# A change to a kernel

A Trainium2 kernel in Tile. Each change is traced through the code before it is run; then its result is given, and at the end why.

## The inputs

From the reference program:

~~~python
D_MODEL = 1024
BATCH = 1
SEQ = 1024
DEPTH = 1
PLE_DIM = 256
EXPAND = 2
D_MIX = EXPAND * D_MODEL
D_HGRN = D_MIX // 2
D_FOX = D_MIX - D_HGRN
HGRN_HEAD_DIM = 128
HGRN_HEADS = D_HGRN // HGRN_HEAD_DIM
FOX_HEAD_DIM = 64
FOX_HEADS = D_FOX // FOX_HEAD_DIM
HGRN_CHUNK = 32
FOX_BLOCK = 128
NORM_EPS = 1e-6
D_IN = 4 * D_HGRN + 4 * D_FOX + FOX_HEADS
SPLIT_POINTS = tuple(D_HGRN * j for j in range(1, 5)) + tuple(4 * D_HGRN + D_FOX * j for j in range(1, 5))
DEPTH_2 = 2
GRID_W = 64
CTX_LEN = 256
N_MIXERS = 2
HEAD_DIM = 64
N_HEADS = D_MODEL // HEAD_DIM
A_KV_HEADS = 4
A_GROUPS = N_HEADS // A_KV_HEADS
A_WINDOW = 128
A_BLOCK = 128
A_INNER = N_HEADS * HEAD_DIM
A_KV_DIM = A_KV_HEADS * HEAD_DIM
A_IN_DIM = 2 * A_INNER + 2 * A_KV_DIM
B_KH_MAX = 8
B_KW = 16
B_QW = 16
B_REG_W = 2 * B_KW
B_INNER = N_HEADS * HEAD_DIM
B_IN_DIM = 4 * B_INNER
ROPE_BASE = 10000.0
LN_EPS = 1e-5
NEG_INF = -1e30
DEEPNORM_ALPHA = (2.0 * DEPTH_2) ** 0.25
N_LAYERS_B = DEPTH_2 // 2
def setup_inputs(seed=0):
    out = dict(first_inputs(seed))
    for name, value in second_inputs(seed + 1).items():
        if name != "x":
            out[name + "_2"] = value
    return out
def setup_inputs(seed=0):
    import zlib
    import numpy as np
    out = dict(_drawn_inputs(seed))
    spreads = {}
    factors = {'b_ada_2': 8.0, 'a_sink_2': 45.56, 'b_rel_bias_2': 4.457, 'ctx_2': 2.828}
    for name, (base, spread) in spreads.items():
        noise = np.random.default_rng([zlib.crc32(name.encode()), seed]).standard_normal(out[name].shape)
        drawn = base * np.exp(spread * noise) if base else spread * noise
        out[name] = __import__('jax').numpy.asarray(drawn.astype(out[name].dtype))
    for name, factor in factors.items():
        out[name] = (out[name] * factor).astype(out[name].dtype)
    return out
~~~

## The kernel

This version passes the check below. Parts that the changes do not touch are left out, as marked.

~~~python
from contextlib import ExitStack
import numpy as np
import concourse.bass as bass
import concourse.tile as tile
from concourse import mybir
from concourse.masks import make_identity
F32 = mybir.dt.float32
F32R = mybir.dt.float32r
BF16 = mybir.dt.bfloat16
I32 = mybir.dt.int32
U32 = mybir.dt.uint32
AF = mybir.ActivationFunctionType
# ... lines 13 to 16 left out
P = 128
BIG = 3.0e38
# ... lines 19 to 21 left out
class Item:
    __slots__ = ("cost", "fn", "w")
    def __init__(self, cost, fn, w=None):
        self.cost, self.fn, self.w = cost, fn, w
def merge(main, fill, span=1.0):
    tm = max(1.0, sum(x.cost for x in main) * span)
    tf = sum(x.cost for x in fill)
    out, i, done, acc = [], 0, 0.0, 0.0
    for it in main:
        while i < len(fill) and done + 0.5 * fill[i].cost <= tf * min(1.0, acc / tm):
            out.append(fill[i])
            done += fill[i].cost
            i += 1
        out.append(it)
        acc += it.cost
    return out + fill[i:]
def mix(items, extra, first=2, step=3):
    out = list(items)
    for x, it in enumerate(extra):
        out.insert(min(first + x * (step + 1), len(out)), it)
    return out
class Kern:
    def __init__(self, tc, ctx, a, out):
        self.tc, self.nc, self.a, self.out = tc, tc.nc, a, out
        nc = self.nc
        self.const = ctx.enter_context(tc.tile_pool(name="const", bufs=1))
        self.wp = ctx.enter_context(tc.tile_pool(name="w", bufs=2))
# ... lines 49 to 55 stand in the diff
                      ("vh_d", [1024, 1024]), ("vx_d", [1024, 1024]),
                      ("gate_d", [4, 1024]), ("h_d", [1024, 1024]), ("y2_d", [8, P, 1280]), ("h2_d", [1024, 1024]),
                      ("hc2_d", [256, 1024]), ("v_d", [1280, 1024]), ("y3_d", [8, P, 1024]),
                      ("rp_d", [16, 23, 64]), ("t_d", [16, 3, 16, 736])):
            setattr(self, n, self.dram.tile(sh, F32, name=n, tag=n))
    def run(self, items):
        ws = [it.w for it in items if isinstance(it.w, tuple)]
# ... lines 63 to 65 left out
        def load_to(k, must=False):
            nonlocal n_load
            while n_load <= min(k, len(ws) - 1):
                src, c0, ncol, k0, nk = ws[n_load][:5]
# ... lines 70 to 73 left out
                raw = self.wp.tile([P, nk, ncol], F32, name="raw", tag="raw", bufs=RAW_BUFS)
                self.nc.sync.dma_start(
                    out=raw, in_=src[k0 * P:(k0 + nk) * P, c0:c0 + ncol].rearrange("(k p) c -> p k c", p=P))
                W[n_load] = raw
                n_load += 1
        def hi_to(k):
            nonlocal n_hi
            while n_hi <= min(k, n_load - 1):
# ... lines 82 to 87 left out
        def split_to(k):
            nonlocal n_split
            hi_to(k)
            while n_split <= min(k, n_load - 1):
                if ws[n_split][5] == "split":
                    raw, hi = W[n_split]
                    lo = self.wp.tile(list(raw.shape), F32R, name="wlo", tag="wlo")
                    self.split_lo(raw, hi, lo)
# ... lines 96 to 106 stand in the diff
            load_to(idx, idx)
            load_to(idx + 1, idx)
            split_to(idx)
            hold = len(it.w) > 6 and it.w[6] == "hold"
            if not hold:
                hi_to(idx + 1)
                if it.cost > 1400:
                    split_to(idx + 1)
            it.fn(W.pop(idx))
# ... lines 116 to 119 left out
    def bank(self, tag, shape):
        return self.ps.tile(shape, F32, name=tag, tag=tag, bufs=self.BANKS[tag])
    def drip(self, n=99):
# ... lines 123 to 128 stand in the diff
        i1 = pool.tile([P, n], I32, name=tag + "i", tag=tag + "i")
        V = nc.vector
        ops = [lambda: V.tensor_scalar(out=m, in0=x, scalar1=mean, scalar2=eps, op0=ALU.mult, op1=ALU.add),
               lambda: V.tensor_scalar(out=i1, in0=m.bitcast(I32), scalar1=1, scalar2=None,
                                       op0=ALU.logical_shift_right),
               lambda: V.tensor_scalar(out=y.bitcast(I32), in0=i1, scalar1=-1.0, scalar2=float(0x5F3759DF),
                                       op0=ALU.mult, op1=ALU.add)]
        for _ in range(3):
            ops += [lambda: V.tensor_tensor(out=w, in0=y, in1=y, op=ALU.mult),
                    lambda: V.scalar_tensor_tensor(out=w, in0=w, scalar=-0.5, in1=m, op0=ALU.mult, op1=ALU.mult),
                    lambda: V.scalar_tensor_tensor(out=y, in0=w, scalar=1.5, in1=y, op0=ALU.add, op1=ALU.mult)]
        self.drops += ops
        if not later:
# ... lines 142 to 146 left out
    def split_hi(self, x, hi, eng="pool"):
        if eng == "pool":
            self.nc.gpsimd.tensor_scalar(out=hi, in0=x, scalar1=1.0, scalar2=0.0, op0=ALU.mult, op1=ALU.add)
# ... lines 150 to 158 left out
    def mm3(self, ps, pairs, first=True, last=True):
# ... lines 160 to 166 left out
        return [[self.up.tile(list(shape), F32R, name=f"u{p}{q}", tag=f"u{p}{q}") for q in range(4)] for p in "hl"]
    def ctx_u(self, pool):
        return [pool.tile([P, 8, 256], F32R, name=f"uc{p}", tag=f"uc{p}") for p in "hl"]
# ... lines 170 to 173 left out
    def proj(self, src, c0, chunks, evac, tag="pz"):
        st = {}
        out = []
        for ci, (t0, n) in enumerate(chunks):
            for part in range(4):
                def fn(w=None, ci=ci, t0=t0, n=n, part=part):
# ... lines 180 to 191 left out
    def stream(self, src, c0, nk, xT, toks, consume, alloc=None):
        st = {}
        out = []
        for k0 in range(0, nk, 2):
            for x, t in enumerate(toks):
                def fn(w=None, k0=k0, x=x, t=t):
# ... lines 198 to 215 left out
    def phase_f(self):
# ... lines 217 to 219 left out
        (sb, s1, sm), close = self.pools(("fs", 2), ("fc", 1), ("fm", 2))
        nw = s1.tile([P, 8], F32, name="nw", tag="nw")
# ... lines 222 to 232 left out
        def norm(ts):
            ss = sm.tile([P, 4], F32, name="ss", tag="ss")
            for j, t in enumerate(ts):
                sq = s1.tile([P, 1024], BF16, name="sq", tag="sq", bufs=2)
                nc.scalar.activation(out=sq, in_=xs[t], func=AF.Square, accum_out=ss[:, j:j + 1])
            n = len(ts)
            r = self.rsqrt(sm, ss[:, 0:n], n, 1.0 / 1024, 1e-6, f"n{n}r")
            for j, t in enumerate(ts):
                x = xs[t]
                if j % 2 == 0:
                    nc.vector.tensor_scalar_mul(out=x, in0=x, scalar1=r[:, j:j + 1])
                else:
                    nc.scalar.activation(out=x, in_=x, func=AF.Copy, scale=r[:, j:j + 1])
# ... lines 246 to 259 left out
        def f_head(h):
            pend = []
# ... lines 262 to 266 left out
            def post():
# ... lines 268 to 270 left out
                for pz, e, t0 in pend:
                    lf = sb.tile([P, 512], F32, name="lf", tag=f"lf{t0}")
                    kk = sb.tile([P, 512], F32, name="kk", tag=f"kk{t0}")
# ... lines 274 to 318 left out
        def values(c0, dst, th, ch):
            def consume(t, acc):
                vs = sb.tile([P, 512], F32, name="vs", tag="vs")
# ... lines 322 to 342 left out
        items = [Item(0, start), Item(0, lambda: norm((0, 1))), Item(0, None, "next"),
                 Item(0, lambda: norm((2, 3))), Item(0, lambda: load_x((4, 5, 6, 7)))]
        items += [Item(436, lambda k=k: transp(0, k)) for k in range(8)]
        items += vals[0][:2] + [Item(0, lambda: norm((4, 5, 6, 7))), Item(0, load_small)]
        items += merge(vals[0][2:], [Item(436, lambda k=k: transp(1, k)) for k in range(8)], 0.8)
        items.append(Item(0, lower))
# ... lines 349 to 354 left out
        for part in order:
# ... lines 356 to 359 left out
            post = nxt
            if part is order[0]:
# ... lines 362 to 368 stand in the diff
        w_in = a["w_in"][0]
        d = {}
        def start():
            (sb, s1), d["close"] = self.pools(("hs", 2), ("h1", 1))
# ... lines 373 to 384 left out
            at, kl = [], []
            for i in range(2):
                at.append(s1.tile([P, 4, P], F32, name="at", tag=f"at{i}"))
                kl.append({64: s1.tile([P, 4, 64], F32, name="kl64", tag=f"kl64_{i}")})
                for h in (32, 16, 8, 4, 2):
                    kl[i][h] = s1.tile([P, 512], F32, name=f"kl{h}", tag=f"kl{h}_{i}")
# ... lines 391 to 400 left out
                t = d["sb"].tile([P, 4, 192], F32, name="qq", tag=f"qq{t0}")
# ... lines 402 to 407 left out
                t = d["sb"].tile([P, 512], F32, name="sg", tag=f"sg{t0}")
# ... lines 409 to 427 left out
        for i, (g, n) in enumerate(seq):
# ... lines 429 to 439 left out
            def fn(g=g, n=n, todo=tuple(todo), extra=tuple(extra)):
# ... lines 441 to 450 left out
            main[slot].append(Item(costs[n], fn))
        items = [Item(0, start), Item(0, lambda: load_v(0)), Item(0, groups[0]["load"])]
# ... lines 453 to 455 left out
        items.append(Item(0, lambda: clear(1)))
        for h in range(8):
# ... lines 458 to 461 left out
                    ada.insert(3 * x, Item(0, lambda: self.drip(4)))
                main[h][-1:-1] = ada
# ... lines 464 to 470 stand in the diff
        h, hf = divmod(g, 2)
        sl = slice(hf * 512, (hf + 1) * 512)
        s = d["g"][g] if "g" in d and g in d["g"] else {}
        c4 = lambda t: t.rearrange("p (c t) -> p c t", c=4)
        def load():
            sb = d["sb"]
            for n, src in (("lf", self.lf_d), ("kk", self.kk_d)):
                s[n] = sb.tile([P, 512], F32, name=n, tag=n)
                nc.sync.dma_start(out=s[n], in_=src[h, :, sl])
        def prep_st():
            sb = d["sb"]
            s["b128"] = sb.tile([P, 512], F32, name="b128", tag="b128", bufs=1)
            s["b32"] = sb.tile([P, 512], F32, name="b32", tag="b32", bufs=1)
            for c in (P, 32):
                nc.vector.tensor_tensor_scan(out=s[f"b{c}"], data0=d["rs"][c], data1=s["lf"], initial=0.0,
                                             op0=ALU.mult, op1=ALU.add)
            b4 = c4(s["b128"])
            ke = s["ke"] = sb.tile([P, 4, P], F32, name="ke", tag="ke", bufs=1)
            nc.vector.tensor_tensor(out=ke, in0=b4[:, :, 127:128].to_broadcast([P, 4, P]), in1=b4, op=ALU.subtract)
            nc.scalar.activation(out=ke, in_=ke, func=AF.Exp)
            nc.gpsimd.tensor_tensor(out=ke, in0=ke, in1=c4(s["kk"]), op=ALU.mult)
        def prep_level(lv):
            sb = d["sb"]
            kl = d["kl"][g % 2]
# ... lines 495 to 543 left out
            Ss = d["sb"].tile([P, 4, P], F32, name="Ss", tag="Ss")
# ... lines 545 to 555 left out
        def level(lv):
            kl, at = d["kl"][g % 2], d["at"][g % 2]
# ... lines 558 to 588 left out
        def out():
# ... lines 590 to 599 left out
            sq = sb.tile([P, 4, P], BF16, name="sq", tag="sq", bufs=1)
# ... lines 601 to 603 left out
            on = s["on"] = sb.tile([P, 4, P], F32, name="on", tag="on", bufs=1)
            def scale():
                for c in range(4):
                    nc.scalar.activation(out=on[:, c, :], in_=o[:, c, :], func=AF.Copy, scale=r[:, c:c + 1])
            self.drops.append(scale)
        def out_t():
            ot = self.bank("tr", [P, 4, P])
            for c in range(4):
                nc.tensor.transpose(ot[:, c, :], s["on"][:, c, :], self.ident)
            y = d["sb"].tile([P, 512], F32, name="y", tag="y")
            nc.vector.scalar_tensor_tensor(out=y, in0=ot.rearrange("p c t -> p (c t)"), scalar=d["gnh"][:, h:h + 1],
                                           in1=d["sg"][g], op0=ALU.mult, op1=ALU.mult)
            nc.sync.dma_start(out=self.y_d[h, :, sl], in_=y)
            s.clear()
        prep = {"ST1": prep_st, "L1": prep_l1}
        pe = {"ST1": st1, "ST2": st2, "L1": level1, "O": out, "OT": out_t}
        for lv in (64, 32, 16, 8, 4, 2):
# ... lines 621 to 648 stand in the diff
    def soft(self, sb, L, parts, init, extra=0):
        nc = self.nc
        m = sb.tile([P, 2], F32, name="m", tag="m", bufs=4)
        n = 0
        for i, (S, b, w) in enumerate(parts):
            nc.vector.tensor_tensor_reduce(out=L[:, n:n + w], in0=S, in1=b, scale=-1.0, scalar=init,
                                           op0=ALU.add, op1=ALU.min, accum_out=m[:, i:i + 1])
            init = m[:, i:i + 1]
            n += w
# ... lines 658 to 674 stand in the diff
            tr = self.bank("tr", [P, 4, P])
            for k in range(c):
                nc.tensor.transpose(tr[:, k, :], Ls[i][:, (k0 + k) * P:(k0 + k + 1) * P], self.ident)
            nc.scalar.activation(out=pTs[i][:, k0:k0 + c, :], in_=tr[:, 0:c, :], func=AF.Copy)
            if k0 + c == u["nk"]:
                Ls.pop(i)
        def pv(p):
            a, b = units[2 * p], units[2 * p + 1]
            ov = a["out"]()
            for x in range(a["nk"]):
                for e, u in enumerate((a, b)):
                    nc.tensor.matmul(out=ov[64 * e:64 * e + 64], lhsT=u["vs"](x), rhs=pTs[2 * p + e][:, x, :],
                                     start=(x == 0), stop=(x == a["nk"] - 1))
            pTs.pop(2 * p)
            pTs.pop(2 * p + 1)
            if finish[p]:
                finish[p]()
        for s in range(n + 3):
            items = segs[min(s, n - 1) // seg]
            if 0 <= s - 2 < n:
                for k0 in range(0, units[s - 2]["nk"], 4):
# ... lines 696 to 699 left out
            if s >= 4 and s % 2 == 0 or s == n + 2:
# ... lines 701 to 703 left out
                if p * 2 + 1 < n:
                    items.append(Item(276 * units[2 * p]["nk"], lambda p=p: pv(p)))
        return segs
    def phase_x(self):
# ... lines 708 to 712 left out
        def start():
            (sb, s1), d["close"] = self.pools(("xs", 2), ("x1", 1))
# ... lines 715 to 719 left out
        def load(j):
            sb = d["sb"]
            d["V"][j] = sb.tile([P, 8, P], F32, name="V", tag="V")
            nc.sync.dma_start(out=d["V"][j], in_=self.vx_d[:, j * P:(j + 1) * P].rearrange("(t p) c -> p t c", p=P))
            d["fb"][j] = [sb.tile([P, 1024], F32, name=f"fb{i}", tag=f"fb{i}") for i in range(2)]
# ... lines 725 to 744 stand in the diff
                t = d["sb"].tile([P, 512], F32, name="sg", tag="sg", bufs=3)
                self.silu_gate(pz, t)
                d["sg"][j, t0 // 512] = t
            return evac
        def unit(j, qb, i):
            nk = qb + 1
            hf, qq = divmod(qb, 4)
            def score():
                kh, kl = d["k"][j]
                fb = d["fb"][j][i]
                st = d["q"][j, hf][i][:, qq * P:(qq + 1) * P]
                parts = []
                for c0 in range(0, nk * P, 512):
                    n = min(512, nk * P - c0)
                    last = c0 + n == nk * P
                    S = self.bank("S", [P, 512])
                    self.scores(S[:, 0:n], st, (kh[i][:, c0:c0 + n], kl[i][:, c0:c0 + n]), not last)
                    if last:
# ... lines 763 to 770 stand in the diff
                return d["ov"][:, qq, :]
            return {"score": score, "nk": nk, "width": 8, "out": out, "cost": 110 * nk + 120,
                    "vs": lambda x: d["V"][j][:, x, 64 * i:64 * i + 64]}
        def finish(j, hf):
            def fn():
                y = d["sg"][j, hf]
                nc.vector.scalar_tensor_tensor(out=y, in0=d["ov"].rearrange("p c t -> p (c t)"), scalar=0.5,
                                               in1=d["sg"][j, hf], op0=ALU.mult, op1=ALU.mult)
                nc.sync.dma_start(out=self.y_d[8 + j, :, hf * 512:(hf + 1) * 512], in_=y)
                if j == 7:
                    self.y_done.add(hf)
            return fn
        half = CHUNKS[:2]
        rhalf = half[::-1]
        items = [Item(0, None, "next"), Item(0, start), Item(0, lambda: load(0))]
# ... lines 786 to 788 left out
        units, fin = [], []
        for j in range(8):
            for qb in (7, 6, 5, 4, 3, 2, 1, 0):
                units += [unit(j, qb, i) for i in range(2)]
                fin.append(finish(j, qb // 4) if qb % 4 == 0 else None)
        for j, main in enumerate(self.attend(units, fin, 16)):
            fill = self.proj(w_in, 7168 + j * P, rhalf, g_evac(j)) if j else []
            if j < 7:
                fill += self.proj(w_in, 5120 + (j + 1) * P, half, k_evac(j + 1))
                fill.append(Item(0, lambda j=j: load(j + 1)))
# ... lines 799 to 802 left out
                items += merge(main, fill, 0.95)
            else:
# ... lines 805 to 811 stand in the diff
        def fn(raw, g):
            if g == 0:
                self.Y[th] = [[None] * 4, [None] * 4]
            if g % 2 == 0:
                for p in range(2):
                    self.Y[th][p][g // 2] = self.up.tile([P, 4, 512], F32R, name=f"u{'hl'[p]}{g // 2}",
                                                     tag=f"u{'hl'[p]}{g // 2}")
            s = slice(g % 2 * 2, g % 2 * 2 + 2)
            self.split(raw, *(self.Y[th][p][g // 2][:, s, :] for p in range(2)), "act")
        return [Item(1, lambda raw, g=g: fn(raw, g), (src, th * 512, 512, 2 * g, 2, "raw",
                                                      lambda g=g: g < 7 or th in self.y_done))
                for g in range(8)]
    def ada_setup(self):
        nc, a, cp = self.nc, self.a, self.const
        self.mod = [cp.tile([P, 24, 2], F32, name=f"mod{l}", tag=f"mod{l}") for l in range(2)]
# ... lines 827 to 875 left out
        tmp = sb.tile([P, n], F32, name="tmp", tag="tmp", bufs=2)
# ... lines 877 to 880 left out
    def mod_items(self, l, r, hs, t0, pool):
        nc = self.nc
        def fn(k):
# ... lines 884 to 890 left out
    def phase_o(self):
        nc, a = self.nc, self.a
        d = {}
        def start():
# ... lines 895 to 900 left out
            d["fn"] = s1.tile([P, 1024], F32, name="fn", tag="fn")
# ... lines 902 to 904 left out
            pr = d["sb"].tile([P, 4, 256], F32, name="pr", tag="pr", bufs=1)
# ... lines 906 to 914 left out
        def w_out(th, ch):
# ... lines 916 to 921 left out
            it = self.stream(a["w_out"][0], ch * 512, 16,
# ... lines 923 to 934 left out
        def gate(th, ch):
            gs = {}
            def consume(t, acc):
                g = gs[t] = d["sb"].tile([P, 512], F32, name="g", tag="g", bufs=4)
                nc.scalar.activation(out=g, in_=acc, func=AF.Tanh, scale=0.5)
            it = self.stream(a["w_ple_gate"][0], ch * 512, 8,
# ... lines 941 to 953 left out
        def norm(th):
            st = {}
            def square(t):
                sb = d["sb"]
                if t == 0:
                    st["ss"] = sb.tile([P, 4], F32, name="ss", tag="ss")
                sq = sb.tile([P, 1024], BF16, name="sq", tag="sq", bufs=1)
                nc.scalar.activation(out=sq, in_=d["h1"][th][t], func=AF.Square, accum_out=st["ss"][:, t:t + 1])
            def root(x):
                if x == 0:
                    st["r"] = self.rsqrt(d["sb"], st["ss"], 4, 1.0 / 1024, 1e-6, "or", True)
                self.drip(2 if x < 5 else 99)
            def scale(t):
                h = d["h1"][th][t]
                nc.vector.scalar_tensor_tensor(out=h, in0=h, scalar=st["r"][:, t:t + 1], in1=d["fn"], op0=ALU.mult,
                                               op1=ALU.mult)
                r0 = th * 512 + t * P
                nc.sync.dma_start(out=self.h_d[r0:r0 + P, :], in_=h)
            return [Item(1, lambda t=t: square(t)) for t in range(4)] + [Item(1, lambda x=x: root(x))
                                                                        for x in range(6)] + [
                Item(1, lambda t=t: scale(t)) for t in range(4)]
        def new_u():
            self.U = self.new_u()
        def mod(th):
            return self.mod_items(0, 0, lambda: d["h1"][th], th * 512, lambda: d["sb"])
# ... lines 979 to 984 left out
        items = [Item(0, start), Item(0, lambda: load_p(1))]
        o11, y0 = w_out(1, 1), self.load_y(0)
# ... lines 987 to 991 left out
        items += merge(w_out(0, 1), t_h(1) + [Item(0, lambda: load_p(0))], 0.6)
        items += s10 + s11[:4] + [p10] + s11[4:] + [Item(0, new_u)]
# ... lines 994 to 1000 stand in the diff
        d = {"q": {}, "k": {}, "sg": {}}
        def start():
            (uc,), d["close_u"] = self.pools(("auc", 1),)
            self.UC = self.ctx_u(uc)
            (s1, sb), d["close"] = self.pools(("a1", 1), ("as", 2))
            self.asb = d["sb"] = sb
            for n, src, w in (("cos", a["c_cos"], 1024), ("sin", a["c_sin"], 1024), ("wm", a["c_win"], 384),
                              ("sk", a["a_sink_2"].to_broadcast([P, 16]), 16)):
                d[n] = s1.tile([P, w], F32, name=n, tag=n)
                nc.sync.dma_start(out=d[n], in_=src)
            zr = s1.tile([P, 1], F32, name="zr", tag="zr")
            nc.vector.memset(zr, 0.0)
            d["zr"] = zr.to_broadcast([P, 256])
            nc.vector.tensor_scalar_mul(out=d["sk"], in0=d["sk"], scalar1=-1.0)
        def ctx_mod(k0):
            def fn(raw):
# ... lines 1017 to 1023 left out
        def values(toks):
            st = {}
            def fn(x, w=None):
# ... lines 1027 to 1037 left out
                if y:
                    nc.scalar.activation(out=self.VA[:, t - 1:t + 1, :],
                                         in_=st["pz"].rearrange("p (t c) -> p t c", t=2), func=AF.Copy)
            out = [Item(0, lambda w: fn(0, w), (w_in, 1280, 256, 0, 4, "split")),
                   Item(2600, lambda w: fn(0, w), (w_in, 1280, 256, 4, 4, "split", "hold"))]
            return out + [Item(2600, lambda x=x: fn(x)) for x in range(1, len(toks))]
        def rope(pz, t0):
            sb = d["sb"]
            t1 = sb.tile([P, 512], F32, name="t1", tag="t1", bufs=1)
            t2 = sb.tile([P, 512], F32, name="t2", tag="t2", bufs=1)
            nc.vector.tensor_tensor(out=t1, in0=pz, in1=d["cos"][:, t0:t0 + 512], op=ALU.mult)
            nc.vector.stream_shuffle(out=t2, in_=pz, mask=[(i + 16) % 32 for i in range(32)])
# ... lines 1050 to 1068 stand in the diff
                t = d["sb"].tile([P, n], F32, name="sg", tag="sg", bufs=3)
                self.silu_gate(pz, t)
                d["sg"][i, t0] = t
            return evac
        def unit(i, qb, e):
            kv = i // 2
            win = [k for k in (qb - 1, qb, qb + 1) if 0 <= k < 8] if qb < 8 else []
            nw = len(win) * P
            kbs = win + [8, 9]
            hd = 2 * i + e
            def score():
                k = [d["k"][kv // 2][p][kv % 2] for p in range(2)]
                st = d["q"][i, qb // 4][e][:, qb % 4 * P:(qb % 4 + 1) * P]
                parts = []
                if nw:
                    S = self.bank("S", [P, nw])
                    c0 = win[0] * P
                    self.scores(S, st, [x[:, c0:c0 + nw] for x in k])
                    moff = (win[0] - (qb - 1)) * P
                    parts.append((S, d["wm"][:, moff:moff + nw], nw))
                S = self.bank("S", [P, 256])
# ... lines 1090 to 1099 stand in the diff
                    d["ov"] = self.bank("ov", [P, 4, P])
                return d["ov"][:, qq, :]
            return {"score": score, "nk": len(kbs), "width": 5, "out": out, "cost": 120 * len(kbs),
                    "vs": lambda x: self.VA[:, kbs[x], kv * 64:kv * 64 + 64]}
        def finish(i, t0, n):
            def fn():
                y = d["sg"][i, t0]
                nc.vector.scalar_tensor_tensor(out=y, in0=d["ov"][:, 0:n // P, :].rearrange("p c t -> p (c t)"),
                                               scalar=0.5, in1=d["sg"][i, t0], op0=ALU.mult, op1=ALU.mult)
                nc.sync.dma_start(out=self.y2_d[i, :, t0:t0 + n], in_=y)
                if i == 7:
                    self.y_done.add(("a", t0))
            return fn
        vals = values((4, 5, 6, 7))
        items = merge(vals, norm, 0.8) + mod1 + close_o + [Item(0, start)]
# ... lines 1115 to 1118 left out
        units, fin = [], []
        for i in range(8):
            for qb in range(10):
                units += [unit(i, qb, e) for e in range(2)]
                fin.append(finish(i, (qb // 4) * 512, 512 if qb < 8 else 256) if qb in (3, 7, 9) else None)
        for i, main in enumerate(self.attend(units, fin, 20)):
# ... lines 1125 to 1131 left out
            if i < 7:
                items += merge(main, fill, 0.95)
            else:
# ... lines 1135 to 1141 stand in the diff
        sl = slice(ch * 512, (ch + 1) * 512)
        tm = sb.tile([P, 512], F32, name="tm", tag="tm")
        nc.vector.tensor_tensor(out=tm, in0=acc, in1=gate[:, sl], op=ALU.mult)
        nc.vector.scalar_tensor_tensor(out=h[:, sl], in0=h[:, sl], scalar=ALPHA, in1=tm, op0=ALU.mult, op1=ALU.add)
# ... lines 1146 to 1183 left out
    def phase_ln0(self):
# ... lines 1185 to 1202 left out
        def load_y(g):
            c0, nt = G[g][:2]
            n = nt * P
            def fn(raw, kg):
                if kg == 0:
                    d["y"][g] = [[], []]
                    for p in range(2):
                        for q in range(2):
                            t = f"u{'hl'[p]}{q}" if g == 0 else f"y{p}{q}"
                            d["y"][g][p].append((self.up if g == 0 else d["s1"]).tile(
                                [P, 4, 512], F32R, name=t, tag=t))
                x = kg % 2 * 2
                yh, yl = (d["y"][g][p][kg // 2][:, x:x + 2, 0:n] for p in range(2))
                self.split(raw, yh, yl, "act")
            return [Item(1, lambda raw, kg=kg: fn(raw, kg),
                         (y2, c0, n, 2 * kg, 2, "raw", lambda: ("a", c0) in self.y_done)) for kg in range(4)]
# ... lines 1219 to 1229 left out
        def norm(g):
            c0, nt, res, dst, gr = G[g]
            def store(t, h):
                if dst is not None:
                    r0 = c0 + t * P
                    nc.sync.dma_start(out=dst[r0:r0 + P, :], in_=h)
            return self.ln_norm(lambda: (d["sb"], d["h"][g], d["lg"], d["lb"]), store)(nt)
# ... lines 1237 to 1241 left out
        def mod(g):
            return self.mod_items(1, G[g][4], lambda: d["h"][g], G[g][0], lambda: d["sb"])
        items = [Item(0, start)] + loads(0) + merge(out(0, 0), load_y(1)) + out(0, 1)
        o10, o11 = out(1, 0), out(1, 1)
        items += loads(1) + merge(o10, norm(0) + [Item(1, new_u)]) + merge(o11, mod(0) + load_y(2))
# ... lines 1247 to 1253 stand in the diff
        w_in = a["b_w_in_2"][0]
        CS = (0, 8, 24, 32)
        CT = (0, 1, 1, 2)
        d = {"q": {}, "k": {}, "sg": {}, "V": {}, "bt": {}}
        def start():
            (s1, sb), d["close"] = self.pools(("b1", 1), ("bs", 2))
# ... lines 1260 to 1264 left out
            zr = s1.tile([P, 1], F32, name="zr", tag="zr")
            nc.vector.memset(zr, 0.0)
            d["zr"] = zr.to_broadcast([P, 256])
        def values(toks, ch):
            def consume(t, acc):
                vs = self.lsb.tile([P, 512], F32, name="vs", tag="tm")
                nc.scalar.activation(out=vs, in_=acc, func=AF.Copy)
                nc.sync.dma_start(out=self.v_d[t * P:(t + 1) * P, ch * 512:(ch + 1) * 512], in_=vs)
            return self.stream(w_in, 2048 + ch * 512, 8, lambda k, t: self.ucols(k, t * P, P), toks, consume)
        def load_v(i):
            src = self.v_d[0:1024, i * P:(i + 1) * P].rearrange("(r c) d -> r c d", c=64)
            def load(x):
# ... lines 1277 to 1282 left out
                else:
                    rc, c = divmod(x, 4)
                    nc.sync.dma_start(out=V[:, x, :], in_=src[4 * rc:4 * rc + 4, CS[c]:CS[c] + 32, :])
            return [Item(1, lambda x=x: load(x)) for x in range(17)]
# ... lines 1287 to 1303 stand in the diff
                t = d["sb"].tile([P, 512], F32, name="sg", tag="sg", bufs=2)
                self.silu_gate(pz, t)
                d["sg"][i, t0 // 512] = t
            return evac
        def bias(i, rg, e, ct):
            b = d["sb"].tile([P, 384], F32, name="bt", tag=f"bt{e}")
            o = ((2 * i + e) * 3 + ct) * 16 * 736 + (4 - 4 * rg) * 32
# ... lines 1311 to 1313 left out
            nc.gpsimd.tensor_tensor(out=bv, in0=bv, op=ALU.add,
                                    in1=d["mr"][:, rg, :].rearrange("p (r o) -> p r o", o=1).to_broadcast([P, 12, 32]))
            nc.gpsimd.tensor_tensor(out=bv, in0=bv, op=ALU.add,
                                    in1=d["mc"][:, ct, :].rearrange("p (o c) -> p o c", o=1).to_broadcast([P, 12, 32]))
            d["bt"][i, rg, e, ct] = b
        order = [(i, rg, ct, e) for i in range(8) for rg in range(2) for ct in range(3) for e in range(2)]
        def unit(i, rg, cb, e):
            ct = CT[cb]
            def score():
                x = order.index((i, rg, ct, e))
                for y in order[x:x + 3]:
                    key = (y[0], y[1], y[3], y[2])
                    if key not in d["bt"]:
                        bias(*key)
                k = [d["k"][i][p][e] for p in range(2)]
                st = d["q"][i, rg][e][:, cb, :]
                S1 = self.bank("S", [P, 384])
                self.scores(S1.rearrange("p (r c) -> p r c", c=32), st,
                            [x[:, 0:1024].rearrange("p (r c) -> p r c", c=64)
                             [:, 4 * rg:4 * rg + 12, CS[cb]:CS[cb] + 32] for x in k])
# ... lines 1334 to 1341 stand in the diff
                return d["ov"][:, cb, :]
            vt = [(rg + x) * 4 + cb for x in range(3)] + [16, 17]
            return {"score": score, "nk": 5, "width": 5, "out": out, "cost": 600,
                    "vs": lambda x: d["V"][i][:, vt[x], 64 * e:64 * e + 64]}
        def finish(i, rg):
            def fn():
                y = sg = d["sg"][i, rg]
                for q in range(8):
                    nc.vector.scalar_tensor_tensor(
                        out=y[:, q * 64:(q + 1) * 64].rearrange("p (b c) -> p b c", b=4),
                        in0=d["ov"][:, :, (7 - q) * 16:(8 - q) * 16], scalar=0.5,
                        in1=sg[:, q * 64:(q + 1) * 64].rearrange("p (b c) -> p b c", b=4), op0=ALU.mult,
                        op1=ALU.mult)
                nc.sync.dma_start(out=self.y3_d[i, :, rg * 512:(rg + 1) * 512], in_=y)
                if i == 7:
                    self.y_done.add(("b", rg))
            return fn
        half = CHUNKS[:2]
        items = merge(values(range(0, 4), 0), mod1) + merge(values(range(0, 4), 1), norm2 + mod2)
# ... lines 1361 to 1365 left out
        units, fin = [], []
        for i in range(8):
            for rg in range(2):
                for cb in range(4):
                    units += [unit(i, rg, cb, e) for e in range(2)]
                    fin.append(finish(i, rg) if cb == 3 else None)
        for i, main in enumerate(self.attend(units, fin, 16)):
            fill = self.proj(w_in, 3072 + i * P, half, g_evac(i)) if i else []
            if i < 7:
                fill += self.proj(w_in, 1024 + (i + 1) * P, CHUNKS, k_evac(i + 1))
                fill += self.proj(w_in, (i + 1) * P, half, q_evac(i + 1))
                for x, it in enumerate(load_v(i + 1)):
                    fill.insert(4 + 2 * x, it)
            if i < 7:
# ... lines 1380 to 1386 stand in the diff
        d = {}
        def start():
            (sb, s1), d["close"] = self.pools(("ls1", 2), ("l11", 1))
            d.update(sb=sb, s1=s1, y={}, h={})
# ... lines 1391 to 1399 left out
        def load_h(t):
            d["h"][t] = d["sb"].tile([P, 1024], F32, name="h", tag="h", bufs=3)
# ... lines 1402 to 1414 left out
        def norm(t):
            return self.ln_norm(lambda: (d["sb"], [d["h"][t]], d["lg"], d["lb"]), lambda _, h: store(t, h))(1)
        wload = [Item(0, new_w)]
        for ch in range(2):
            for k0 in range(0, 8, 2):
                wload.append(Item(0, lambda raw, ch=ch, k0=k0: keep(raw, ch, k0), (wsrc, ch * 512, 512, k0, 2, "raw")))
        items = [Item(0, start), Item(0, lambda: load_h(0))]
        prev = []
        for t in range(8):
            if t < 7:
                items.append(Item(0, lambda t=t: load_h(t + 1)))
            items.append(Item(1400, lambda y, t=t: first(t, y),
                              (y3, t * P, P, 0, 8, "split", lambda t=t: ("b", t // 4) in self.y_done)))
            items += prev
# ... lines 1429 to 1435 stand in the diff
            o, norm_o, mod_o, close_o = self.phase_o()
            y_a, ln, mod1, norm2, mod2, close_l, close_u = self.phase_ln0()
            items += o + self.phase_a(norm_o, mod_o, close_o, y_a)
            wload, ln1 = self.phase_ln1()
            items += ln + self.phase_b(mod1, norm2, mod2, close_l, close_u, wload) + ln1
            self.run(items)
def consts():
# ... lines 1443 to 1448 left out
    for i, h in enumerate((32, 16, 8, 4, 2, 1)):
# ... lines 1450 to 1497 left out
~~~

## The check

Each version is built for the chip and then run in the instruction-level simulator with its race detector on. The run must end, and the outputs must be finite and agree with the reference within bounds. A version can fail by a data race, a semaphore race, a deadlock, NaN or inf, wrong values, a read of memory that it has not written, or a refusal by the build. The simulator fills memory that was never written with NaN and refuses most reads of bytes that still belong to an earlier tile. Tile gives a tile its slot at its first write; tiles of one tag take their slots in the order in which the code first writes them, while other ready work may be reordered; a deadlock over slots is found when the kernel is built.

## Change 1, to the kernel above

~~~diff
--- before.py
+++ after.py
@@ -49,7 +49,7 @@
         self.up = ctx.enter_context(tc.tile_pool(name="u", bufs=1))
         self.ps = ctx.enter_context(tc.tile_pool(name="ps", bufs=1, space=PSUM))
         self.dram = ctx.enter_context(tc.tile_pool(name="dram", bufs=1, space=DRAM))
-        self.drops = []
+        self.drops, self.later = [], []
         self.ident = self.const.tile([P, P], F32, name="ident", tag="ident")
         make_identity(nc, self.ident)
         for n, sh in (("lf_d", [8, P, 1024]), ("kk_d", [8, P, 1024]), ("fsum", [16, 1024]), ("y_d", [16, P, 1024]),
@@ -96,11 +96,12 @@
                     W[n_split] = (hi, lo)
                 n_split += 1
         for it in items:
+            self.tick(it)
             if it.w == "next":
                 load_to(idx + 2)
                 split_to(idx + 1)
                 continue
-            if it.w is None:
+            if it.w in (None, "flush"):
                 it.fn()
                 continue
             idx += 1
@@ -123,6 +124,14 @@
         while self.drops and n:
             self.drops.pop(0)()
             n -= 1
+    def after(self, n, fn):
+        self.later.append([n, fn])
+    def tick(self, it):
+        flush = it.w == "flush"
+        for x in self.later:
+            x[0] -= it.cost > 100
+        while self.later and (flush or self.later[0][0] <= 0):
+            self.later.pop(0)[1]()
     def rsqrt(self, pool, x, n, mean, eps, tag, later=False):
         nc = self.nc
         m, y, w = (pool.tile([P, n], F32, name=tag + c, tag=tag + c) for c in "myw")
@@ -362,7 +371,7 @@
                 items += [Item(0, fox_setup), Item(0, bias_pad)]
             if part is order[4]:
                 items.append(Item(0, self.ada_setup))
-        items.append(Item(0, close))
+        items.append(Item(0, close, "flush"))
         return items
     def phase_h(self):
         nc, a = self.nc, self.a
@@ -464,7 +473,7 @@
             if h < 7:
                 fill = fill + self.proj(w_in, (h + 1) * P, CHUNKS[:2], q_evac(h + 1))
             items += merge(main[h], fill, 0.93 if h < 7 else 0.6)
-        items.append(Item(0, lambda: d["close"]()))
+        items.append(Item(0, lambda: d["close"](), "flush"))
         return items
     def hgrn_group(self, d, g):
         nc = self.nc
@@ -621,28 +630,47 @@
             prep[f"L{lv}"] = lambda lv=lv: prep_level(lv)
             pe[f"L{lv}"] = lambda lv=lv: level(lv)
         return {"load": load, "prep": prep, "pe": pe, "q0": prep_q0}
-    def split_k(self, src, kh, kl, sl):
+    def split_k(self, src, kh, kl, sl, done, lag=0):
         nc = self.nc
-        for e in range(2):
-            r = slice(64 * e, 64 * e + 64)
-            nc.scalar.activation(out=kh[e][r, sl], in_=src[r], func=AF.Copy)
-            nc.vector.tensor_tensor(out=kl[e][r, sl], in0=src[r], in1=kh[e][r, sl].bitcast(F32), op=ALU.subtract)
+        rows = [slice(64 * e, 64 * e + 64) for e in range(2)]
+        def low():
+            for e, r in enumerate(rows):
+                nc.vector.tensor_tensor(out=kl[e][r, sl], in0=src[r], in1=kh[e][r, sl].bitcast(F32),
+                                        op=ALU.subtract)
+            self.dup_k(kh, kl, sl)
+            done()
+        def high():
+            for e, r in enumerate(rows):
+                nc.scalar.activation(out=kh[e][r, sl], in_=src[r], func=AF.Copy)
+            self.after(1, low)
+        if lag:
+            self.after(lag, high)
+        else:
+            high()
     def dup_k(self, kh, kl, sl):
         for e in range(2):
             r, ro = slice(64 * e, 64 * e + 64), slice(64 - 64 * e, 128 - 64 * e)
             for t in (kh[e], kl[e]):
                 self.nc.sync.dma_start(out=t[ro, sl].bitcast(F32), in_=t[r, sl].bitcast(F32))
-    def split_q(self, src, qs, views=((lambda t: t, lambda t: t),)):
+    def split_q(self, src, qs, done, views=((lambda t: t, lambda t: t),), lag=0):
         nc = self.nc
-        for e in range(2):
-            r = slice(64 * e, 64 * e + 64)
-            for vs, vd in views:
-                nc.scalar.activation(out=vd(qs[e][r]), in_=vs(src[r]), func=AF.Copy, scale=0.125)
-        for e in range(2):
-            r, ro = slice(64 * e, 64 * e + 64), slice(64 - 64 * e, 128 - 64 * e)
-            for vs, vd in views:
-                nc.vector.scalar_tensor_tensor(out=vd(qs[e][ro]), in0=vs(src[r]), scalar=0.125,
-                                               in1=vd(qs[e][r]).bitcast(F32), op0=ALU.mult, op1=ALU.subtract)
+        def low():
+            for e in range(2):
+                r, ro = slice(64 * e, 64 * e + 64), slice(64 - 64 * e, 128 - 64 * e)
+                for vs, vd in views:
+                    nc.vector.scalar_tensor_tensor(out=vd(qs[e][ro]), in0=vs(src[r]), scalar=0.125,
+                                                   in1=vd(qs[e][r]).bitcast(F32), op0=ALU.mult, op1=ALU.subtract)
+            done()
+        def high():
+            for e in range(2):
+                r = slice(64 * e, 64 * e + 64)
+                for vs, vd in views:
+                    nc.scalar.activation(out=vd(qs[e][r]), in_=vs(src[r]), func=AF.Copy, scale=0.125)
+            self.after(1, low)
+        if lag:
+            self.after(lag, high)
+        else:
+            high()
     def scores(self, S, q, ks, stop=True):
         for i, k in enumerate(ks):
             self.nc.tensor.matmul(out=S, lhsT=q, rhs=k, start=(i == 0), stop=(stop and i == 1))
@@ -658,17 +686,27 @@
         l = sb.tile([P, 1], F32, name="l", tag="l", bufs=4)
         nc.scalar.activation(out=L[:, 0:n + extra], in_=L[:, 0:n + extra], func=AF.Exp, scale=-1.0, bias=init,
                              accum_out=l)
-        nc.vector.reciprocal(out=l, in_=l)
-        nc.vector.tensor_scalar_mul(out=L[:, 0:n], in0=L[:, 0:n], scalar1=l)
+        def finish():
+            nc.vector.reciprocal(out=l, in_=l)
+            nc.vector.tensor_scalar_mul(out=L[:, 0:n], in0=L[:, 0:n], scalar1=l)
+        return finish
     def attend(self, units, finish, seg):
         nc = self.nc
         n = len(units)
         Ls, pTs = {}, {}
         segs = [[] for _ in range(n // seg)]
+        pend = []
+        def scale():
+            while pend:
+                pend.pop()()
         def score(i):
-            Ls[i] = units[i]["score"]()
+            Ls[i], fin = units[i]["score"]()
+            scale()
+            pend.append(fin)
         def transp(i, k0):
             u = units[i]
+            if i == n - 1:
+                scale()
             if k0 == 0:
                 pTs[i] = self.asb.tile([P, u["width"], P], F32, name="pT", tag="pT", bufs=3)
             c = min(4, u["nk"] - k0)
@@ -725,20 +763,19 @@
             for i in range(2):
                 nc.sync.dma_start(out=d["fb"][j][i],
                                   in_=self.fsum[2 * j + i:2 * j + i + 1, :].to_broadcast([P, 1024]))
+        kk = {}
         def k_evac(j):
             def evac(pz, t0, n):
                 sb = d["sb"]
                 if t0 == 0:
-                    d["k"][j] = [[sb.tile([P, 1024], F32R, name=f"k{p}{i}", tag=f"k{p}{i}") for i in range(2)]
-                                 for p in "hl"]
-                self.split_k(pz, *d["k"][j], slice(t0, t0 + n))
-                self.dup_k(*d["k"][j], slice(t0, t0 + n))
+                    kk[j] = [[sb.tile([P, 1024], F32R, name=f"k{p}{i}", tag=f"k{p}{i}") for i in range(2)]
+                             for p in "hl"]
+                self.split_k(pz, *kk[j], slice(t0, t0 + n), lambda: d["k"].update({j: kk[j]}) if t0 else None)
             return evac
         def q_evac(j):
             def evac(pz, t0, n):
                 q = [d["sb"].tile([P, 512], F32R, name=f"q{i}", tag=f"q{i}", bufs=3) for i in range(2)]
-                self.split_q(pz, q)
-                d["q"][j, t0 // 512] = q
+                self.split_q(pz, q, lambda: d["q"].update({(j, t0 // 512): q}))
             return evac
         def g_evac(j):
             def evac(pz, t0, n):
@@ -763,8 +800,7 @@
                         nc.tensor.matmul(out=S[:, n - P:n], lhsT=d["ib"], rhs=d["cm"], start=False, stop=True)
                     parts.append((S[:, 0:n], fb[:, c0:c0 + n], n))
                 L = d["sb"].tile([P, 1024], F32, name="L", tag="L")
-                self.soft(d["sb"], L, parts, BIG)
-                return L
+                return L, self.soft(d["sb"], L, parts, BIG)
             def out():
                 if qq == 3:
                     d["ov"] = self.bank("ov", [P, 4, P])
@@ -805,7 +841,7 @@
                 yl = self.load_y(1)
                 n = len(main) * 45 // 100
                 items += merge(main[:n], fill) + merge(main[n:], yl[:7], 0.9) + yl[7:]
-        items.append(Item(0, lambda: d["close"]()))
+        items.append(Item(0, lambda: d["close"](), "flush"))
         return items
     def load_y(self, th):
         src = self.y_d.rearrange("k p t -> (k p) t")
@@ -994,7 +1030,7 @@
         th0, tp0 = t_h(0), t_p(0)
         items += th0[:4] + [p11] + tp0 + th0[4:]
         items += merge(s00, norm(1)) + merge(s01[:4] + [p00] + s01[4:], mod(1), 0.9) + [p01]
-        return items, norm(0), mod(0), [Item(0, lambda: d["close"]())]
+        return items, norm(0), mod(0), [Item(0, lambda: d["close"](), "flush")]
     def phase_a(self, norm, mod1, close_o, y_load):
         nc, a = self.nc, self.a
         w_in = a["a_w_in_2"][0]
@@ -1050,19 +1086,22 @@
             nc.gpsimd.tensor_tensor(out=t2, in0=t2, in1=d["sin"][:, t0:t0 + 512], op=ALU.mult)
             nc.gpsimd.tensor_tensor(out=t1, in0=t1, in1=t2, op=ALU.add)
             return t1
+        kk = {}
         def k_evac(kp):
             def evac(pz, t0, n):
                 if t0 == 0:
-                    d["k"][kp] = [[d["sb"].tile([P, 1280], F32R, name=f"k{p}{e}", tag=f"k{p}{e}", bufs=1 + e)
-                                   for e in range(2)] for p in "hl"]
-                self.split_k(rope(pz, t0) if t0 < 1024 else pz, *d["k"][kp], slice(t0, t0 + n))
-                self.dup_k(*d["k"][kp], slice(t0, t0 + n))
+                    kk[kp] = [[d["sb"].tile([P, 1280], F32R, name=f"k{p}{e}", tag=f"k{p}{e}", bufs=1 + e)
+                               for e in range(2)] for p in "hl"]
+                rot = t0 < 1024
+                self.split_k(rope(pz, t0) if rot else pz, *kk[kp], slice(t0, t0 + n),
+                             lambda: None if rot else d["k"].update({kp: kk[kp]}), 2 if rot else 0)
             return evac
         def q_evac(i):
             def evac(pz, t0, n):
-                q = d["q"][i, t0 // 512] = [d["sb"].tile([P, 512], F32R, name=f"q{e}", tag=f"q{e}", bufs=4)
-                                            for e in range(2)]
-                self.split_q(rope(pz, t0) if t0 < 1024 else pz, q, ((lambda t: t, lambda t: t[:, 0:n]),))
+                q = [d["sb"].tile([P, 512], F32R, name=f"q{e}", tag=f"q{e}", bufs=4) for e in range(2)]
+                rot = t0 < 1024
+                self.split_q(rope(pz, t0) if rot else pz, q, lambda: d["q"].update({(i, t0 // 512): q}),
+                             ((lambda t: t, lambda t: t[:, 0:n]),), 2 if rot else 0)
             return evac
         def g_evac(i):
             def evac(pz, t0, n):
@@ -1090,10 +1129,8 @@
                 self.scores(S, st, [x[:, 1024:1280] for x in k])
                 parts.append((S, d["zr"], 256))
                 L = d["sb"].tile([P, 641], F32, name="L", tag="L")
-                nc.gpsimd.tensor_scalar(out=L[:, nw + 256:nw + 257], in0=d["sk"][:, hd:hd + 1], scalar1=1.0,
-                                        scalar2=0.0, op0=ALU.mult, op1=ALU.add)
-                self.soft(d["sb"], L, parts, d["sk"][:, hd:hd + 1], 1)
-                return L
+                nc.vector.tensor_copy(out=L[:, nw + 256:nw + 257], in_=d["sk"][:, hd:hd + 1])
+                return L, self.soft(d["sb"], L, parts, d["sk"][:, hd:hd + 1], 1)
             def out():
                 qq = qb % 4
                 if qq == 0:
@@ -1135,7 +1172,7 @@
                 ada = [x for c in range(16, 24) for x in self.ada_items(1, c)]
                 n, m = len(main) * 45 // 100, len(main) * 70 // 100
                 items += merge(main[:n], fill) + merge(main[n:m], ada[:8]) + merge(main[m:], y_load + ada[8:])
-        items += [Item(0, lambda: d["close"]()), Item(0, lambda: d["close_u"]()), Item(0, lambda: self.close_va())]
+        items += [Item(0, lambda: d["close"](), "flush"), Item(0, lambda: d["close_u"]()), Item(0, lambda: self.close_va())]
         return items
     def ln_half(self, sb, h, acc, ch, gate):
         nc = self.nc
@@ -1247,7 +1284,7 @@
         items += loads(2)
         n1 = norm(1)
         items += merge(out(2, 0), n1[:10]) + merge(out(2, 1), n1[10:])
-        return (load_y(0), items, mod(1), norm(2), mod(2), [Item(0, lambda: d["close"]())],
+        return (load_y(0), items, mod(1), norm(2), mod(2), [Item(0, lambda: d["close"](), "flush")],
                 [Item(0, lambda: d["close_u"]())])
     def phase_b(self, mod1, norm2, mod2, close_l, close_u, wload):
         nc, a = self.nc, self.a
@@ -1287,17 +1324,17 @@
         def q_evac(i):
             def evac(pz, t0, n):
                 q = [d["sb"].tile([P, 4, P], F32R, name=f"q{e}", tag=f"q{e}", bufs=3) for e in range(2)]
-                self.split_q(pz, q, [(lambda t, y=y: t[:, y * 64:(y + 1) * 64].rearrange("p (b c) -> p b c", b=4),
+                self.split_q(pz, q, lambda: d["q"].update({(i, t0 // 512): q}), [(lambda t, y=y: t[:, y * 64:(y + 1) * 64].rearrange("p (b c) -> p b c", b=4),
                                       lambda t, y=y: t[:, :, (7 - y) * 16:(8 - y) * 16]) for y in range(8)])
-                d["q"][i, t0 // 512] = q
             return evac
+        kk = {}
         def k_evac(i):
             def evac(pz, t0, n):
                 if t0 == 0:
-                    d["k"][i] = [[d["sb"].tile([P, 1280], F32R, name=f"k{p}{e}", tag=f"k{p}{e}") for e in range(2)]
-                                 for p in "hl"]
-                self.split_k(pz, *d["k"][i], slice(t0, t0 + n))
-                self.dup_k(*d["k"][i], slice(t0, t0 + n))
+                    kk[i] = [[d["sb"].tile([P, 1280], F32R, name=f"k{p}{e}", tag=f"k{p}{e}") for e in range(2)]
+                             for p in "hl"]
+                self.split_k(pz, *kk[i], slice(t0, t0 + n),
+                             lambda: d["k"].update({i: kk[i]}) if t0 == 1024 else None)
             return evac
         def g_evac(i):
             def evac(pz, t0, n):
@@ -1334,8 +1371,7 @@
                 S2 = self.bank("S", [P, 256])
                 self.scores(S2, st, [x[:, 1024:1280] for x in k])
                 L = d["sb"].tile([P, 640], F32, name="L", tag="L")
-                self.soft(d["sb"], L, ((S1, d["bt"][i, rg, e, ct], 384), (S2, d["zr"], 256)), BIG)
-                return L
+                return L, self.soft(d["sb"], L, ((S1, d["bt"][i, rg, e, ct], 384), (S2, d["zr"], 256)), BIG)
             def out():
                 if cb == 0:
                     d["ov"] = self.bank("ov", [P, 4, P])
@@ -1380,7 +1416,7 @@
                 items += merge(main, fill, 0.95)
             else:
                 items += merge(main, fill + wload, 0.95)
-        return items + [Item(0, lambda: d["close"]())] + close_u
+        return items + [Item(0, lambda: d["close"](), "flush")] + close_u
     def phase_ln1(self):
         nc, a = self.nc, self.a
         wsrc = a["b_w_out_2"][0]
@@ -1429,7 +1465,7 @@
             items.append(Item(5200, lambda t=t: out(t, 1)))
             prev = norm(t)
         items += prev
-        return wload, items + [Item(0, lambda: d["close"]())]
+        return wload, items + [Item(0, lambda: d["close"](), "flush")]
     def build(self):
         with self.tc.manual_schedule():
             items = self.phase_f() + self.phase_h() + self.phase_x()
~~~

### Trace

1. Hunks in order.
 - `__init__`: adds the list `self.later`.
 - `run`: calls `self.tick(it)` before each item and accepts `w == "flush"`.
 - `after`/`tick`: a FIFO of counted callbacks.
 - Every phase's `close` item gets `"flush"`.
 - `split_k`, `split_q`: a `high` part (ScalarE) and a `low` part (VectorE, plus the `dup_k` DMAs for k), with `done` callbacks. They touch PSUM tag `pz` and SBUF tags `q*`, `k*`, `t1`.
 - `soft`: returns a closure with the reciprocal and the scaling of `L`.
 - `attend`: holds that closure in `pend`.
 - `phase_x`, `phase_a`, `phase_b`: `kk` dictionaries; `d["k"]`, `d["q"]` are filled by `done`; the scores return pairs.
 - `phase_a`: lag 2 after rope, and the sink column of `L` is copied by VectorE instead of GpSimd.

2. `tick` by hand. Lag 0: an evac runs inside item E. `high` is emitted at once and `after(1, low)` appends `[1, low]`. At the next item with `cost > 100` the count goes to 0 and `low` runs inside `tick`, before that item's `fn`. Cheap items subtract `False`. So a lag-0 `done` always precedes the next costly item.

3. Lag 2: E appends `[2, high]`. Tick E+1 gives 1. Tick E+2 gives 0, so `high` runs and appends `[1, low]`; the while loop sees 1 and stops. Tick E+3 runs `low`. Only costly items are counted. The decrement loop ends before any callback appends, so the list is not altered during iteration.

4. Could the FIFO hold a lag-0 entry behind a lag-2 one? In `phase_a` the k chunk at 512 has lag 2 and the ctx chunk lag 0. `proj` has `for part in range(4)` per chunk, so the ctx evac comes at least four items after the previous one. The chunk-512 `low` is gone by E+3 if each part costs over 100. The exact cost is in left-out lines, but a part covers a quarter of a 1024-deep contraction over 256 or 512 columns, and neighbouring matmul items print 436 to 5200. The head of the list is then empty when ctx appends.

5. Is `pz` read after its slot is wanted by a later tile? For lag 0, `low` reads `src[r]`, which is PSUM. The next `proj` part is a costly item, so `low` is emitted before that part creates and writes a new `pz`. Even one buffer would not yield a late read from a dead tile. For lag 2, `src` is `t1`, not `pz`: `rope` emits all reads of `pz` inside the evac.

6. `t1` has `bufs=1`, and it is now read up to E+3. The next rope is in the next chunk's evac, at E+4 or later, since four parts lie between and merged attention items only add ticks. The new first write of `t1` therefore follows both old readers in program order, and it waits on them rather than the reverse. No slot cycle forms. Margin: one tick.

7. Are the keys there when a score looks them up? Score costs are `110 * nk + 120` (at least 230), `120 * len(kbs)` (at least 240) and 600, if the items carry the printed `"cost"` (the append is in left-out lines). For `phase_x` and `phase_b`, step 2 places `done` before the very next score, even if the last fill item ends the segment. The `phase_x` k callback fires for `t0 == 512`; the `phase_b` one for `t0 == 1024`, the last of `CHUNKS`.

8. `phase_a` has three ticks. `d["k"][kp]` is set by the ctx chunk, whose lag is 0 and whose FIFO predecessors are done. For q, unit (i+1, qb 0) needs `(i+1, 0)`. The fill order there is left out; with chunk 0 first, eight more parts follow before the segment ends. Even otherwise, `merge(main, fill, 0.95)` leaves several main items after the fill. Units qb 4 and qb 8 come many scores later. The initial projections are also left out, so the first lookup of segment 0 rests on the same chunk order.

9. Contents before the read. `kh[e]`, `kl[e]` own halves come from `high` and the subtract; `dup_k` fills the opposite halves by DMA, emitted inside `low` before `done()`. The q tiles get `qs[e][r]` from `high` and `qs[e][ro]` from `low`. All 128 rows are written before a score uses them. The closures keep `kh`, `kl`, `sl`, `q`, `t0` per call, and `rows` is fixed, so no late binding changes a slice. In `phase_b` the views list is the fourth argument, matching `done, views, lag`.

10. Do delayed writes upset slot order? The first write of `q*` moves later, in FIFO order, hence tag order is unchanged. `k{p}0` has `bufs=1` in `phase_a`: kp 1 may take it only after kv 0 is finished, and a later first write can only help. `k{p}1` has two slots.

11. `soft`/`attend`, first trips: score(0) leaves `pend=[fin0]`. Score(1) emits its minimum and Exp, then `scale()` runs fin0, and `pend=[fin1]`. At s=2 `transp(0)` reads a scaled `L`. Middle trip: score(9) emits fin8, and `transp(8)` belongs to s=10. Last: `transp(n-2)` follows score(n-1), which emitted fin(n-2); `transp(n-1)` has `if i == n - 1: scale()`. Every `L` is scaled exactly once before transposition.

12. Does deferral strand a slot? `l` and `m` have four buffers and one extra unit of life. `L` still dies at its transposes, and its scaling is emitted before those. On VectorE, the reciprocal for i-1 waits for ScalarE's Exp(i-1), which was emitted earlier and needs nothing later on VectorE. No cycle. As the Trainium skill on VectorE says, a same-engine read-after-write is not safe by the drain alone; Tile's tracked dependencies put the wait between reciprocal and scaling.

13. The sink column: `nc.vector.tensor_copy(out=L[:, nw + 256:nw + 257], in_=d["sk"][:, hd:hd + 1])`. Both operands are fp32 in SBUF, legal on VectorE, and the value equals the old multiply by 1 plus 0. Column 640 lies inside `[P, 641]` for nw = 384. It is written before Exp reads `L[:, 0:n + extra]`, and the tracked dependency orders the two engines.

14. Pool closes: at `"flush"` `tick` empties the list, including any `low` that a flushed `high` appends, before `close` runs. `close_u` follows a flush in the same list. A `"flush"` string is not a tuple, so `ws` and `idx` stay aligned; a tuple `w` compared with `(None, "flush")` is simply unequal.

15. Weighing. No tile grows and no tag is added, so space is unchanged. The riskiest new access is the late read of single-buffered `t1`; `for part in range(4)` closes it, three ticks against four parts. The residual doubt is a dictionary lookup or part cost in left-out lines. The forecast is that the version passes.

Verdict before the run: it passes the check (chance of passing: 88 in 100).

### Result

The version passed the check.

## Why change 1 passed

A near version deadlocked:

~~~text
DeadlockException: Deadlock detected!
Tile t1_13802 (needed by I-13804, InstTensorTensor from kernel.py::1084) is waiting for a slot of tag 't1' (without tag= or offset=, a tile's tag is its name) of pool 'as' (bufs=1); all of that tag's slots are held by t1_13769.
Tile tmp_13831 (needed by I-13832, InstActivation from kernel.py::913) is waiting for a slot of tag 'tmp' (without tag= or offset=, a tile's tag is its name) of pool 'as' (bufs=2); all of that tag's slots are held by tmp_13817, tmp_13824.
[cut]
~~~

From that version to this one:

~~~diff
--- before.py
+++ after.py
@@ -131,5 +131,5 @@
         for x in self.later:
             x[0] -= it.cost > 100
-        while self.later and (flush or self.later[0][0] < 0):
+        while self.later and (flush or self.later[0][0] <= 0):
             self.later.pop(0)[1]()
     def rsqrt(self, pool, x, n, mean, eps, tag, later=False):
~~~

The spot that the message names is `t1` in `rope`, allocated with `bufs=1`. In `phase_a` the rotated chunks use lag 2, so `high` and `low` read `t1` after the evac of item E. With `self.later[0][0] <= 0`, and each item dearer than 100, `high` is emitted in the tick before E+3's predecessor, E+2, and `low` in the tick before E+3. `for part in range(4)` puts the next chunk's evac no earlier than E+4. Both old readers of `t1` are therefore emitted before the next `rope` writes it.

With `< 0` every callback waits one counted item longer: `high` slips one, to E+3, and `low`, which `high` queues, slips two, to E+5. The evac at E+4 then writes a new `t1` while a read of the old one is still to be emitted behind it. The message shows this: `t1_13802`, needed by I-13804 in `rope`, waits for the one slot held by `t1_13769`. The slot frees only after `low`, which stands later in the code. The `tmp_13831` line is likely a knock-on wait; the rest is cut.

The deciding rule, that a slot is freed only after all readers of its old tile, and that under `manual_schedule()` a reader written later on the same engine cannot run ahead of the write that needs the slot, comes from the message and the language's slot and schedule handling. The near version got no program.

On a chip. No chip run of this version is shown, and a pass in the simulator leaves that open.

The trace in hindsight. The forecast was right. Steps 3 and 6 decided it: `low` at E+3, the next `rope` at E+4 or later, "Margin: one tick". In the near version `low` slips two ticks, one more than that margin, and the build deadlocks.

Two side claims are false. Step 12, "`l` and `m` have four buffers and one extra unit of life": `finish` touches only `l` and `L`; `m` is last read by the Exp, as before. Step 4, "neighbouring matmul items print 436 to 5200": step 7's own floor for `phase_a` scores is 240. Neither changes the result, since 240 exceeds 100.

Part costs (steps 4 and 6) and the fill order and appended score cost (steps 7 and 8) rested on left-out lines. The pass settles that the build finds no slot cycle and the lookups succeed.

To carry over. When reads of a single-buffered tile are deferred by a count of items, count the exact item at which the last read is emitted, including the comparison's equality case, against the earliest item that writes the tag's next tile.
